# A change to a kernel

A Trainium2 kernel in Tile. Each change is traced through the code before it is run; then its result is given, and at the end why.

## The inputs

From the reference program:

~~~python
D_MODEL = 1024
BATCH = 1
SEQ = 1024
DEPTH = 1
MLSTM_HEADS = 4
MLSTM_WIDTH = D_MODEL
MLSTM_HEAD_DIM = MLSTM_WIDTH // MLSTM_HEADS
MLSTM_CHUNK = 128
CONV_WIDTH = 4
S5_WIDTH = D_MODEL // 2
S5_GROUP = 16
S5_GROUPS = S5_WIDTH // S5_GROUP
S5_STATE = 64
DT_MIN = 0.001
DT_MAX = 0.1
N_BRANCHES = 2
NORM_EPS = 1e-6
IN_TOTAL = 3 * MLSTM_WIDTH + 2 * MLSTM_HEADS + 2 * S5_WIDTH + N_BRANCHES * D_MODEL
kernel_name = "hybrid_mlstm_s5_gated_block"
_first_inputs = setup_inputs
_narrow_inputs = setup_inputs
~~~

The reference program's inputs, by name, type and shape:

~~~text
x: float32 [1, 1024, 1024]
norm_pre_g: float32 [1, 1024]
w_in: float32 [1, 1024, 6152]
conv_w: float32 [1, 4, 1024]
conv_b: float32 [1, 1024]
w_q: float32 [1, 4, 256, 256]
w_k: float32 [1, 4, 256, 256]
w_v: float32 [1, 4, 256, 256]
b_i: float32 [1, 4]
b_f: float32 [1, 4]
head_g: float32 [1, 1024]
skip_a: float32 [1, 1024]
w_a_out: float32 [1, 1024, 1024]
lam_re: float32 [1, 32, 64]
lam_im: float32 [1, 32, 64]
log_dt: float32 [1, 32]
B_re: float32 [1, 32, 64, 16]
B_im: float32 [1, 32, 64, 16]
C_re: float32 [1, 32, 16, 64]
C_im: float32 [1, 32, 16, 64]
D_skip: float32 [1, 32, 16]
w_glu: float32 [1, 512, 512]
b_glu: float32 [1, 512]
w_b_out: float32 [1, 512, 1024]
w_o: float32 [1, 1024, 1024]
norm_post_g: float32 [1, 1024]
~~~

## The kernel

This version passes the check below. Parts that the changes do not touch are left out, as marked.

~~~python
import math
from collections import deque
from contextlib import ExitStack
import concourse.bass as bass
import concourse.tile as tile
from concourse import mybir
from concourse._compat import with_exitstack
from concourse.masks import make_identity
F32 = mybir.dt.float32
F32R = mybir.dt.float32r
I32 = mybir.dt.int32
AF = mybir.ActivationFunctionType
ALU = mybir.AluOpType
PSUM = bass.MemoryType.PSUM
P = 128
L = 1024
D = 1024
KT = D // P
H = 4
DH = 256
NCH = 8
G = 32
GP = 16
NS = 64
NG = 16
TS = 8
DV = DH + 2
EPS = 1e-6
NEG = -1.0e30
OFF_U, OFF_Z, OFF_O, OFF_IF, OFF_UB, OFF_ZB, OFF_G = 0, 1024, 2048, 3072, 3080, 3592, 4104
@with_exitstack
def hybrid_block(ctx, tc, x, norm_pre_g, w_in, conv_w, conv_b, w_q, w_k, w_v, b_i, b_f, head_g,
# ... lines 33 to 36 left out
    V, A, PE, PL, SY = nc.vector, nc.scalar, nc.tensor, nc.gpsimd, nc.sync
    def sbpool(name, bufs=1):
        return tc.tile_pool(name=name, bufs=bufs, reuse_waits="tile")
    main = ctx.enter_context(sbpool("main"))
    wp = ctx.enter_context(sbpool("wp", 2))
    ps = ctx.enter_context(tc.tile_pool(name="ps", bufs=1, space=PSUM))
    def bank():
        return ps.tile([P, 512], F32, tag="pp", bufs=3, name="pp")
    def mbank():
        return ps.tile([P, 512], F32, tag="pm", bufs=5, name="pm")
    dscr = ctx.enter_context(tc.tile_pool(name="dscr", bufs=1, space=bass.MemoryType.DRAM))
    t1_d = dscr.tile([D, L], F32, name="t1_d")
    t2_d = dscr.tile([D, L], F32, name="t2_d")
    zb_d = dscr.tile([512, L], F32, name="zb_d")
    yg_d = dscr.tile([512, L], F32, name="yg_d")
    gb_d = dscr.tile([D, L], F32, name="gb_d")
    pa_d = dscr.tile([D, L], F32, name="pa_d")
    yh_d = dscr.tile([768, L], F32, name="yh_d")
    yl_d = dscr.tile([768, L], F32, name="yl_d")
    cs_d = dscr.tile([D, L], F32, name="cs_d")
    sz_d = dscr.tile([D, L], F32, name="sz_d")
    so_d = dscr.tile([L, D], F32, name="so_d")
    int_d = dscr.tile([32, P], F32, name="int_d")
    nm_d = dscr.tile([32, P], F32, name="nm_d")
    ident = main.tile([P, P], F32, name="ident")
    make_identity(nc, ident)
    halfm = main.tile([P, 8], F32, name="halfm")
    PL.memset(halfm, -0.5)
    pending = deque()
    def store(dst, src):
        pending.append(lambda: SY.dma_start(dst, src))
    stage2 = []
    def defer(f, n=1):
        stage2.append([n, f])
    def step2():
        old = list(stage2)
        stage2.clear()
        for n, f in old:
            if n > 1:
                stage2.append([n - 1, f])
            else:
                f()
    def flush2():
        while stage2:
            step2()
    def tick():
        while pending:
            pending.popleft()()
    xh = [main.tile([P, L], F32R, tag=f"xh{k}", name=f"xh{k}") for k in range(KT)]
    xl = [main.tile([P, L], F32R, tag=f"xl{k}", name=f"xl{k}") for k in range(KT)]
    def dma_w(parts, kt, ncol):
        step = max(1, 1056 // ncol)
        raws = []
        for k0 in range(0, kt, step):
            n = min(step, kt - k0)
            raw = wp.tile([P, n, ncol], F32, tag="wr", name="wr")
# ... lines 93 to 100 left out
    def split_w(kt, ncol, raws):
        wh = wp.tile([P, kt, ncol], F32R, tag="wh", name="wh")
        wl = wp.tile([P, kt, ncol], F32R, tag="wl", name="wl")
        for k0, n, raw in raws:
            A.activation(wh[:, k0:k0 + n, :], raw, AF.Copy)
            V.tensor_tensor(wl[:, k0:k0 + n, :], raw, wh[:, k0:k0 + n, :].bitcast(F32),
                            op=ALU.subtract)
        return wh, wl
# ... lines 109 to 111 left out
    ready = deque()
    def plan(key, parts, kt, ncol):
        order.append((key, parts, kt, ncol))
    def fetch():
        if order and not raw_q:
            key, parts, kt, ncol = order.popleft()
            raw_q.append((key, kt, ncol, dma_w(parts, kt, ncol)))
    def pump():
        if not ready:
            fetch()
            if raw_q:
                key, kt, ncol, raws = raw_q.popleft()
                ready.append((key, split_w(kt, ncol, raws)))
        pending.append(fetch)
    def take(key, ahead=True):
        pump()
        k, w = ready.popleft()
        assert k == key, (k, key)
        if ahead:
            pump()
        return w
    def win_piece(off, n=256):
        return [w0[:, off:off + n]]
    def dot3(o, lh, ll, rh, rl, k, first, last):
        PE.matmul(o, lh, rh, start=first, stop=False)
        PE.matmul(o, lh, rl, start=False, stop=False)
        PE.matmul(o, ll, rh, start=False, stop=last)
    def proj_cm(o, w, mcol, rh, rl, sl, ks=None, first=True, last=True):
        wh, wl = w
        ks = list(range(len(rh))) if ks is None else ks
        for i, k in enumerate(ks):
            dot3(o, wh[:, i, mcol:mcol + P], wl[:, i, mcol:mcol + P], rh[k][:, sl], rl[k][:, sl], k,
                 first and i == 0, last and i == len(ks) - 1)
    def proj_tm(o, lhs_h, lhs_l, w, c0, n, nk):
        wh, wl = w
        for k in range(nk):
            dot3(o, lhs_h(k), lhs_l(k), wh[:, k, c0:c0 + n], wl[:, k, c0:c0 + n], k, k == 0,
                 k == nk - 1)
    HS = [slice(0, 512), slice(512, 1024)]
    fillers = deque()
    def run(u):
        tick()
        pre, body = u
        if pre:
            pre()
        if fillers and fillers[0][0]:
            fillers[0][0]()
            fillers[0] = (None,) + fillers[0][1:]
        new = len(stage2)
        body()
        fresh = stage2[new:]
        del stage2[new:]
        step2()
        stage2.extend(fresh)
    def fill(n=1):
        for _ in range(n):
            if fillers:
                run(fillers.popleft())
    def unit(body, pre=None):
        return (pre, body)
    for i in range(1):
        plan(("g", i), win_piece(OFF_G + 256 * i), KT, 256)
    for i in range(2):
        plan(("ub", i), win_piece(OFF_UB + 256 * i), KT, 256)
    for i in range(1, 8):
        plan(("g", i), win_piece(OFF_G + 256 * i), KT, 256)
    for i in range(2):
        plan(("zb", i), win_piece(OFF_ZB + 256 * i), KT, 256)
    plan("glu", [w_glu[0]], 4, 512)
    for i in range(2):
        plan(("yb", i), [w_b_out[0][:, 512 * i:512 * i + 512]], 4, 512)
    for h in range(H):
        if h == 0:
            plan(("o", 0), [w0[:, OFF_O:OFF_O + 256], w0[:, OFF_IF:OFF_IF + 8]], KT, 264)
        else:
            plan(("z", h), win_piece(OFF_Z + DH * h), KT, 256)
            plan(("o", h), win_piece(OFF_O + DH * h), KT, 256)
        if h == 0:
            plan(("z", h), win_piece(OFF_Z + DH * h), KT, 256)
        plan(("u", h), win_piece(OFF_U + DH * h), KT, 256)
        plan(("qkv", h), [w_q[0, h], w_k[0, h], w_v[0, h]], 2, 768)
    for i in range(4):
        plan(("ya", i), [w_a_out[0][0:768, 256 * i:256 * i + 256]], 6, 256)
    plan("ya3", [w_a_out[0][768:1024, :]], 2, 1024)
    for i in range(4):
        plan(("wo", i), [w_o[0][:, 256 * i:256 * i + 256]], KT, 256)
    pa = ExitStack()
    gp_ = pa.enter_context(sbpool("gp", 3))
    prep = ExitStack()
    xp = prep.enter_context(sbpool("xp", 8))
    ssx = xp.tile([P, NCH], F32, tag="ssx", bufs=1, name="ssx")
    def load_x(t):
        xt = xp.tile([P, D], F32, tag="xt", name="xt")
        SY.dma_start(xt, x[0, t * P:(t + 1) * P, :])
        return xt
    def norm_x(t, xt):
        s = ssx[:, t:t + 1]
        jk = xp.tile([P, D], F32, tag="junk", bufs=2, name="junk")
        A.activation(jk, xt, AF.Square, accum_out=s)
        PL.tensor_scalar(s, s, 1.0 / D, EPS, op0=ALU.mult, op1=ALU.add)
        PL.tensor_tensor(s, s, halfm[:, 0:1], op=ALU.pow)
        V.tensor_scalar(xt, xt, s, None, op0=ALU.mult)
    def evac_x(hf, k, pt):
        A.activation(xh[k][:, HS[hf]], pt, AF.Copy, scale=gpre[:, k:k + 1])
        V.scalar_tensor_tensor(xl[k][:, HS[hf]], pt, gpre[:, k:k + 1],
                               xh[k][:, HS[hf]].bitcast(F32), op0=ALU.mult, op1=ALU.subtract)
    def trans_x(hf, k, xts):
        pt = mbank()
        for t in range(4):
            PE.transpose(pt[:, t * P:(t + 1) * P], xts[t][:, k * P:(k + 1) * P], ident)
        evac_x(hf, k, pt)
    def spill_tanh(o, dst):
        t = gp_.tile([P, 512], F32, tag="tg", bufs=3, name="tg")
        A.activation(t, o, AF.Tanh, scale=0.5)
        store(dst, t)
    cur = {}
    def g_unit(i, m, hf):
        if m == 0 and hf == 0:
            cur["g"] = take(("g", i))
        o = bank()
        proj_cm(o, cur["g"], m * P, xh, xl, HS[hf])
        ct = 2 * i + m
        dst = (t1_d if ct < 8 else t2_d)[(ct % 8) * P:(ct % 8 + 1) * P, HS[hf]]
        spill_tanh(o, dst)
    def zb_unit(i, m, hf):
        if m == 0 and hf == 0:
            cur["zb"] = take(("zb", i))
        o = bank()
        proj_cm(o, cur["zb"], m * P, xh, xl, HS[hf])
        t = gp_.tile([P, 512], F32, tag="tg", bufs=3, name="tg")
        A.activation(t, o, AF.Tanh, scale=0.5)
        V.scalar_tensor_tensor(t, t, 1.0, o, op0=ALU.add, op1=ALU.mult)
        ct = 2 * i + m
        store(zb_d[ct * P:(ct + 1) * P, HS[hf]], t)
    xts = [load_x(t) for t in range(4)]
    NPAR = 68
    prow = xp.tile([NPAR, P], F32, tag="prow", bufs=1, name="prow")
# ... lines 249 to 257 left out
    par = main.tile([P, NPAR], F32, name="par")
# ... lines 259 to 276 left out
    V.tensor_scalar(bgl, bgl, 0.5, None, op0=ALU.mult)
# ... lines 278 to 291 left out
    def b4k(name, shape, bufs=1, tag=None):
        return sp.tile(list(shape), F32, tag=tag or name, bufs=bufs, name=name)
    def ub_unit(pc, j):
        if j == 0:
            cur["ub"] = take(("ub", pc))
            for q in range(2):
                u0s[2 * pc + q] = b4k("u0", (P, 8, TS, NG), 4)
        o = bank()
        proj_tm(o[:, :256], lambda k: xh[k][:, j::TS], lambda k: xl[k][:, j::TS], cur["ub"], 0, 256,
                KT)
        for q in range(2):
            A.copy(u0s[2 * pc + q][:, :, j, :],
                   o[:, q * P:(q + 1) * P].rearrange("p (g m) -> p g m", m=NG))
    def ut_half(b, hb):
        if hb == 0:
            ut[b] = b4k("ut", (P, 8, P), 4)
        pt = mbank()
        for g in range(4):
            PE.transpose(pt[:, g * P:(g + 1) * P],
                         u0s[b][:, 4 * hb + g].rearrange("p j m -> p (j m)"), ident)
        A.copy(ut[b][:, 4 * hb:4 * hb + 4].rearrange("p g c -> p (g c)"), pt)
    ub_steps = deque((pc, j) for pc in range(2) for j in range(TS))
    def ubstep():
        if ub_steps:
            pc, j = ub_steps.popleft()
            run(unit(lambda: ub_unit(pc, j)))
            if pc and j % 2:
                ut_half(j // 4, j // 2 % 2)
    def small(name, shape=(P, GP)):
        return sp.tile(list(shape), F32, name=name, tag=name)
    prm = sp.tile([GP, 3, P], F32, name="prm", tag="w_i")
# ... lines 323 to 332 left out
    craw = sp.tile([P, 2, 2, P], F32, name="craw", tag="w_r")
# ... lines 334 to 344 left out
    pt = mbank()
# ... lines 346 to 350 left out
    pt = mbank()
# ... lines 352 to 359 left out
    ubstep()
    def tt(o, a, b, op):
        V.tensor_tensor(o, a, b, op=op)
    def mul(o, a, b):
        tt(o, a, b, ALU.mult)
# ... lines 365 to 373 left out
        V.tensor_scalar(w_, k_, 127.0, magic, op0=ALU.add, op1=ALU.add)
        V.tensor_scalar(w_.bitcast(I32), w_.bitcast(I32), 23, None, op0=ALU.logical_shift_left)
# ... lines 376 to 403 left out
    A.activation(hs, rr, AF.Sin, scale=0.5)
# ... lines 405 to 444 left out
    def bc(a, shape):
        return a.to_broadcast(shape)
    ubstep()
    cmul(pw_r[:, :, 2], pw_i[:, :, 2], a_r, a_i, a_r, a_i)
    for lo, n in ((2, 2), (4, 4)):
# ... lines 450 to 487 left out
        for hf in range(2):
# ... lines 489 to 491 left out
        for hf in range(2):
# ... lines 493 to 501 left out
        sh = [P, 4, TS, NG]
# ... lines 503 to 507 left out
        sh = [P, 4, 9, NG]
# ... lines 509 to 531 left out
    def s5_w(b):
        q = st[b]
        wt = b4k("wt", (P, 2, 4, P))
        for ri, w in enumerate(q["w"]):
            pt = mbank()
            for g in range(4):
                PE.transpose(pt[:, g * P:(g + 1) * P], w[:, g].rearrange("p s m -> p (s m)"), ident)
            A.copy(wt[:, ri].rearrange("p g c -> p (g c)"), pt)
        q["wt"] = wt
# ... lines 541 to 578 left out
        V.tensor_tensor_scan(zr, rf, zr, 0.0, op0=ALU.mult, op1=ALU.add)
        V.tensor_tensor_scan(zi, rf, zi, 0.0, op0=ALU.mult, op1=ALU.add)
# ... lines 581 to 614 left out
    def s5_out(b):
        ysb = st[b]["y"]
        yg = b4k("yg", (P, L), 4, "u0")
        for th_ in range(2):
            pt = mbank()
            for t in range(4):
                PE.transpose(pt[:, t * P:(t + 1) * P],
                             ysb[:, 4 * th_ + t].rearrange("p g n -> p (g n)"), ident)
            A.activation(yg.rearrange("p (c t) -> p t c", t=TS)[:, 4 * th_:4 * th_ + 4, :],
                         pt.rearrange("p (t c) -> p t c", t=4), AF.Gelu_apprx_tanh)
        store(yg_d[b * P:(b + 1) * P, :], yg)
# ... lines 626 to 655 left out
    for k in range(4):
        a = gq.tile([P, L], F32, name=f"yg{k}")
        SY.dma_start(a, yg_d[k * P:(k + 1) * P, :])
        hi = gq.tile([P, L], F32R, name=f"ygh{k}")
        lo = gq.tile([P, L], F32R, name=f"ygl{k}")
        A.activation(hi, a, AF.Copy)
        V.tensor_tensor(lo, a, hi.bitcast(F32), op=ALU.subtract)
# ... lines 663 to 665 left out
    ybh = [gq.tile([P, L], F32R, name=f"ybh{k}") for k in range(4)]
    ybl = [gq.tile([P, L], F32R, name=f"ybl{k}") for k in range(4)]
    aux = {}
    def load_aux(key, src):
        t = gq.tile([P, 512], F32, tag="aux", bufs=4, name="aux")
        SY.dma_start(t, src)
        aux[key] = t
    def glu_unit(m, hf):
        if m == 0 and hf == 0:
            cur["glu"] = take("glu")
        zt_ = aux.pop((0, m, hf))
        o = bank()
        proj_cm(o, cur["glu"], m * P, ygh, ygl, HS[hf])
        t = gp_.tile([P, 512], F32, tag="tg", bufs=3, name="tg")
        A.activation(t, o, AF.Tanh, scale=0.5, bias=bgl[:, m:m + 1])
        V.scalar_tensor_tensor(t, t, 1.0, yg[m][:, HS[hf]], op0=ALU.add, op1=ALU.mult)
        mul(t, t, zt_)
        A.activation(ybh[m][:, HS[hf]], t, AF.Copy)
        tt(ybl[m][:, HS[hf]], t, ybh[m][:, HS[hf]].bitcast(F32), ALU.subtract)
    def yb_unit(i, m, hf):
        if m == 0 and hf == 0:
            cur["yb"] = take(("yb", i))
        ct = 4 * i + m
        t2 = aux.pop((1, ct, hf))
        o = bank()
        proj_cm(o, cur["yb"], m * P, ybh, ybl, HS[hf])
        V.scalar_tensor_tensor(t2, t2, 1.0, o, op0=ALU.add, op1=ALU.mult)
        store(gb_d[ct * P:(ct + 1) * P, HS[hf]], t2)
    fill(2)
    tick()
    for hf in range(2):
        for m in range(4):
            fillers.append(unit(lambda m=m, hf=hf: glu_unit(m, hf),
                                lambda m=m, hf=hf: load_aux((0, m, hf), zb_d[m * P:(m + 1) * P, HS[hf]])))
    for i in range(2):
        for hf in range(2):
            for m in range(4):
                ct = 4 * i + m
                fillers.append(unit(lambda i=i, m=m, hf=hf: yb_unit(i, m, hf),
                                    lambda ct=ct, hf=hf: load_aux((1, ct, hf), t2_d[ct * P:(ct + 1) * P, HS[hf]])))
    while fillers:
        fill()
    tick()
    gl.close()
    pa.close()
    hb_ = ExitStack()
    hp = hb_.enter_context(sbpool("hp"))
    def ht(shape, name, bufs, dt_=F32):
        return hp.tile(list(shape), dt_, tag=name, bufs=bufs, name=name)
    def const(shape, name):
        return hp.tile(list(shape), F32, name=name, tag=name)
# ... lines 717 to 719 left out
    tri = const((P, P), "tri")
    PL.memset(tri, 1.0)
    PL.affine_select(tri, tri, pattern=[[1, P]], compare_op=ALU.is_ge, fill=0.0, base=0,
                     channel_multiplier=-1)
    msk = const((P, P), "msk")
    PL.memset(msk, 0.0)
    PL.affine_select(msk, msk, pattern=[[1, P]], compare_op=ALU.is_ge, fill=NEG, base=0,
                     channel_multiplier=-1)
    onc = const((P, 1), "onc")
    PL.memset(onc, 1.0)
    gall = const((P, 8, NCH), "gall")
    so = {}
    def o_unit(h, c):
        if c == 0:
            cur["o"] = take(("o", h))
        n = 264 if h == 0 else 256
        o = bank()
        cs = slice(c * P, (c + 1) * P)
        proj_tm(o[:, :n], lambda k: xh[k][:, cs], lambda k: xl[k][:, cs], cur["o"], 0, n, KT)
        t = ht((P, DH), "sow", 2)
        A.activation(t, o[:, :DH], AF.Tanh, scale=0.5)
        store(so_d[cs, h * DH:(h + 1) * DH], t)
        if h and c == NCH - 1:
            pump()
        if h == 0:
            tt(gall[:, :, c], o[:, 256:264], bif, ALU.add)
    aT = {}
    def gates_1():
        ig, fx = gall[:, 0:4, :].rearrange("p h c -> p (h c)"), gall[:, 4:8, :].rearrange("p h c -> p (h c)")
        ab, e, z, z2, pl, lf = (const((P, 32), n) for n in ("g_ab", "g_e", "g_z", "g_z2", "g_pl", "g_lf"))
        V.scalar_tensor_tensor(ab, fx, -1.0, fx, op0=ALU.mult, op1=ALU.max)
        A.activation(e, ab, AF.Exp, scale=-1.0)
        V.tensor_scalar(z, e, 2.0, None, op0=ALU.add)
        V.reciprocal(z, z)
# ... lines 754 to 760 left out
        V.tensor_scalar(lf, fx, 0.0, None, op0=ALU.min)
        V.scalar_tensor_tensor(lf, pl, -2.0, lf, op0=ALU.mult, op1=ALU.add)
        aT["lf"], aT["ig"] = lf, ig
    def gates_2():
        lf, ig = aT["lf"], aT["ig"]
        pb = mbank()
        PE.matmul(pb[:, 0:32], tri, lf, start=True, stop=True)
        b_t, a_t = const((P, 32), "g_b"), const((P, 32), "g_a")
        A.copy(b_t, pb[:, 0:32])
        tt(a_t, ig, b_t, ALU.subtract)
        aT["a"], aT["b"] = a_t, b_t
    def gates_3():
        lf, a_t = aT["lf"], aT["a"]
        p2 = mbank()
        PE.transpose(p2[:32, :P], a_t, ident)
        cm = ht((32, P), "hr", 5)
        at_ = ht((32, P), "hr", 5)
        V.tensor_copy(at_, p2[:32, :P])
        V.tensor_tensor_scan(cm, at_, at_, NEG, op0=ALU.max, op1=ALU.max)
        aT["cm"] = cm
    def gates_4():
        lf, cm = aT["lf"], aT["cm"]
        p3 = mbank()
        PE.transpose(p3[:1, 0:32], cm[:, P - 1:P], ident[:32, :32])
        p4 = mbank()
        PE.matmul(p4[:1, 0:32], onc, lf, start=True, stop=True)
        rows = const((1, 3, 32), "g_rows")
        V.tensor_copy(rows[:, 0, :], p3[:1, 0:32])
        V.tensor_copy(rows[:, 1, :], p4[:1, 0:32])
        PL.memset(rows[:, 2, :], NEG)
        for h in range(H):
            s = slice(8 * h, 8 * h + 7)
            V.tensor_tensor_scan(rows[:, 2, 8 * h + 1:8 * h + 8], rows[:, 0, s], rows[:, 1, s], NEG,
                                 op0=ALU.max, op1=ALU.add)
        aT["rows"] = rows
    def gates_5():
        rows, cm, b_t = aT["rows"], aT["cm"], aT["b"]
        p5 = mbank()
        PE.matmul(p5[:32, 0:1], rows[:, 2, :], onc[0:1, :], start=True, stop=True)
        mp = const((32, 1), "g_mp")
        V.tensor_copy(mp, p5[:32, 0:1])
        M = ht((32, P), "hr", 5)
        V.tensor_scalar(M, cm, mp, None, op0=ALU.max)
        it = ht((32, P), "hr", 5)
        A.activation(it, M, AF.Exp, scale=-1.0, bias=mp)
        SY.dma_start(int_d, it)
        nm = ht((32, P), "hr", 5)
        V.tensor_scalar(nm, M, -1.0, None, op0=ALU.mult)
        SY.dma_start(nm_d, nm)
        aT["M"] = M
    def gates_6():
        M, b_t = aT["M"], aT["b"]
        p6 = mbank()
        PE.transpose(p6[:, 0:32], M, ident[:32, :32])
        eb = const((P, 32), "g_eb")
        tt(eb, p6[:, 0:32], b_t, ALU.add)
        A.activation(eb, eb, AF.Exp, scale=-1.0)
        aT["E"] = eb
    dts, its = {}, {}
    def decay_load(h, q):
        r0 = 8 * h + 4 * q
        d_ = ht((P, 4, P), "dec", 3)
        SY.dma_start(d_, nm_d[r0:r0 + 4, :].partition_broadcast(P))
        i_ = ht((P, 4, P), "int", 3)
        SY.dma_start(i_, int_d[r0:r0 + 4, :].partition_broadcast(P))
        dts[h, q], its[h, q] = d_, i_
    def decay(h, q):
        r0 = 8 * h + 4 * q
        d_ = dts[h, q]
        tt(d_, d_, bc(msk.unsqueeze(1), [P, 4, P]), ALU.add)
        for c in range(4):
            A.activation(d_[:, c, :], d_[:, c, :], AF.Exp, bias=aT["a"][:, r0 + c:r0 + c + 1])
    csk, szt, uhl, chl = {}, {}, {}, {}
    halo = {}
    def u_unit(h, m, hf):
        if m == 0 and hf == 0:
            cur["u"] = take(("u", h), h == 0)
        o = bank()
        proj_cm(o, cur["u"], m * P, xh, xl, HS[hf])
        ct = 2 * h + m
        hi, lo = ht((P, 512), "hlh", 6, F32R), ht((P, 512), "hll", 6, F32R)
        A.activation(hi, o, AF.Copy)
        tt(lo, o, hi.bitcast(F32), ALU.subtract)
        uhl[h, m, hf] = (hi, lo)
        acc = ht((P, 512), "t2k", 5)
        A.activation(acc, o, AF.Identity, scale=cw[:, 3, ct:ct + 1], bias=cb[:, ct:ct + 1])
        if hf == 0:
            hl_ = ht((P, 4), "halo", 4)
            V.tensor_copy(hl_[:, 0:3], o[:, 509:512])
            halo[h, m] = hl_
        for j in (2, 1, 0):
            s = 3 - j
            V.scalar_tensor_tensor(acc[:, s:], o[:, :512 - s], cw[:, j, ct:ct + 1], acc[:, s:],
                                   op0=ALU.mult, op1=ALU.add)
            if hf == 1:
                V.scalar_tensor_tensor(acc[:, :s], halo[h, m][:, 3 - s:3], cw[:, j, ct:ct + 1],
                                       acc[:, :s], op0=ALU.mult, op1=ALU.add)
        defer(lambda: u_act(h, m, hf, acc), 2 if m and hf else 1)
    def u_act(h, m, hf, acc):
        ct = 2 * h + m
        t = ht((P, 512), "t2k", 5)
        A.activation(t, acc, AF.Tanh, scale=0.5)
        V.scalar_tensor_tensor(acc, t, 1.0, acc, op0=ALU.add, op1=ALU.mult)
        hi, lo = ht((P, 512), "hlh", 6, F32R), ht((P, 512), "hll", 6, F32R)
        A.activation(hi, acc, AF.Copy)
        tt(lo, acc, hi.bitcast(F32), ALU.subtract)
        chl[h, m, hf] = (hi, lo)
        cs_ = ht((P, 512), "t2k", 5)
        PL.tensor_scalar(cs_, acc, sk[:, ct:ct + 1], 0.0, op0=ALU.mult, op1=ALU.add)
        store(cs_d[ct * P:(ct + 1) * P, HS[hf]], cs_)
    def z_unit(h, m, hf):
        if m == 0 and hf == 0:
            cur["z"] = take(("z", h))
        o = bank()
        proj_cm(o, cur["z"], m * P, xh, xl, HS[hf])
        t = ht((P, 512), "t2k", 5)
        A.activation(t, o, AF.Tanh, scale=0.5)
        V.scalar_tensor_tensor(t, t, 1.0, o, op0=ALU.add, op1=ALU.mult)
        ct = 2 * h + m
        store(sz_d[ct * P:(ct + 1) * P, HS[hf]], t)
    qt, kt, vt = {}, {}, {}
    def v_unit(h, hf):
        if hf == 0:
            cur["qkv"] = take(("qkv", h), False)
        w = cur["qkv"]
        v_ = ht((P, 4, DV), "v", 2)
        PL.memset(v_[:, :, DH:DH + 1], 1.0)
        PL.memset(v_[:, :, DH + 1:DV], 0.0)
        for c in range(4):
            o = bank()
            cs = slice(c * P, (c + 1) * P)
            proj_tm(o[:, :DH], lambda k: uhl[h, k, hf][0][:, cs], lambda k: uhl[h, k, hf][1][:, cs],
                    w, 2 * DH, DH, 2)
            A.copy(v_[:, c, :DH], o[:, :DH])
        vt[h, hf] = v_
        if hf == 1:
            pump()
    def qk_unit(h, hf, which):
        w = cur["qkv"]
        r = ht((P, 2, 512), "qk"[which], 2)
        for m in range(2):
            o = bank()
            proj_cm(o, w, which * DH + m * P, [chl[h, k, hf][0] for k in range(2)],
                    [chl[h, k, hf][1] for k in range(2)], slice(0, 512))
            A.activation(r[:, m, :], o, AF.Copy, scale=0.5 if which == 0 else 0.5 / 16.0)
        (qt if which == 0 else kt)[h, hf] = r
    hst = {}
    def load_so(h, c):
        t = ht((P, DH), "so", 3)
        SY.dma_start(t, so_d[c * P:(c + 1) * P, h * DH:(h + 1) * DH])
        so[h, c] = t
    def load_cz(h, hf):
        for m in range(2):
            ct = 2 * h + m
            for dst, src in ((csk, cs_d), (szt, sz_d)):
                t = ht((P, 512), "cz", 4)
                SY.dma_start(t, src[ct * P:(ct + 1) * P, HS[hf]])
                dst[h, m, hf] = t
    def attn_a(h, c):
        hf, cl = c // 4, c % 4
        sl = slice(cl * P, (cl + 1) * P)
        q_, k_ = qt[h, hf], kt[h, hf]
        d_, i_ = dts[h, hf], its[h, hf]
        sc = mbank()
        for m in range(2):
            PE.matmul(sc[:, :P], k_[:, m, sl], q_[:, m, sl], start=m == 0, stop=m == 1)
        s_ = ht((P, P), "sT", 2)
        mul(s_, sc[:, :P], d_[:, cl, :])
        q2 = None
        if c > 0:
            q2 = ht((P, 2, P), "q2", 2)
            mul(q2, q_[:, :, sl], bc(i_[:, cl, :].unsqueeze(1), [P, 2, P]))
        ks_ = None
        if c < NCH - 1:
            pt = mbank()
            for m in range(2):
                PE.transpose(pt[:, m * P:(m + 1) * P], k_[:, m, sl], ident)
            ks_ = ht((P, DH), "ks", 2)
            A.activation(ks_, pt[:, :DH], AF.Copy, scale=d_[:, cl, P - 1:P])
        hst[h, c] = (s_, q2, ks_)
    ctm = {}
    def attn_b(h, c):
        hf, cl = c // 4, c % 4
        s_, q2, ks_ = hst.pop((h, c))
        v_ = vt[h, hf][:, cl, :]
        r = 8 * h + c
        if c < NCH - 1:
            new = ht((P, 2, DV), "ct", 2)
            for m in range(2):
                pc = mbank()
                PE.matmul(pc[:, :DV], ks_[:, m * P:(m + 1) * P], v_, start=True, stop=True)
                if c == 0:
                    A.copy(new[:, m, :], pc[:, :DV])
                else:
                    V.scalar_tensor_tensor(new[:, m, :], ctm["c"][:, m, :],
                                           its[h, hf][:, cl, P - 1:P], pc[:, :DV], op0=ALU.mult,
                                           op1=ALU.add)
        o = mbank()
        PE.matmul(o[:, :DV], s_, v_, start=True, stop=c == 0)
        if c > 0:
            for m in range(2):
                PE.matmul(o[:, :DV], q2[:, m, :], ctm["c"][:, m, :], start=False, stop=m == 1)
        if c < NCH - 1:
            ctm["c"] = new
        if cl == 0:
            hst["rd"] = ht((P, 4), "rd", 2)
            hst["ss"] = ht((P, 4), "ss", 2)
            hst["hr"] = []
        rd, ss = hst["rd"], hst["ss"]
        V.tensor_scalar(rd[:, cl:cl + 1], o[:, DH:DH + 1], -1.0, aT["E"][:, r:r + 1], op0=ALU.mult,
                        op1=ALU.max)
        tt(rd[:, cl:cl + 1], o[:, DH:DH + 1], rd[:, cl:cl + 1], ALU.max)
        V.reciprocal(rd[:, cl:cl + 1], rd[:, cl:cl + 1])
        hr = ht((P, DH), "hr", 5)
        V.scalar_tensor_tensor(hr, so.pop((h, c)), 1.0, o[:, :DH], op0=ALU.add, op1=ALU.mult)
        jk = ht((P, DH), "jk", 1)
        A.activation(jk, hr, AF.Square, scale=rd[:, cl:cl + 1], accum_out=ss[:, cl:cl + 1])
        hst["hr"].append(hr)
    yh, yl = {}, {}
    def attn_c(h, hf):
        rd, ss, hrs = hst["rd"], hst["ss"], hst["hr"]
        PL.tensor_scalar(ss, ss, 0.25 / DH, EPS, op0=ALU.mult, op1=ALU.add)
        PL.tensor_tensor(ss, ss, halfm[:, 0:4], op=ALU.pow)
        PL.tensor_tensor(ss, ss, rd, op=ALU.mult)
        for c in range(4):
            V.tensor_scalar(hrs[c], hrs[c], ss[:, c:c + 1], None, op0=ALU.mult)
        return hrs
    def attn_d(h, hf, hrs):
        ts_ = []
        for m in range(2):
            ct = 2 * h + m
            pt = mbank()
            for c in range(4):
                PE.transpose(pt[:, c * P:(c + 1) * P], hrs[c][:, m * P:(m + 1) * P], ident)
            t = ht((P, 512), "t2k", 5)
            V.scalar_tensor_tensor(t, pt, hg[:, ct:ct + 1], csk.pop((h, m, hf)), op0=ALU.mult,
                                   op1=ALU.add)
            mul(t, t, szt.pop((h, m, hf)))
            ts_.append(t)
        defer(lambda: attn_e(h, hf, ts_))
    def attn_e(h, hf, ts_):
        outs = []
        for m in range(2):
            ct = 2 * h + m
            if h < H - 1:
                outs.append((ht((P, 512), "t2k", 5, F32R), ts_[m].bitcast(F32R)))
            else:
                outs.append((yh[ct][:, HS[hf]], yl[ct][:, HS[hf]]))
            A.activation(outs[m][0], ts_[m], AF.Copy)
        for m in range(2):
            ct = 2 * h + m
            hi, lo = outs[m]
            tt(lo, ts_[m], hi.bitcast(F32), ALU.subtract)
            if h < H - 1:
                store(yh_d[ct * P:(ct + 1) * P, HS[hf]], hi.bitcast(F32))
                store(yl_d[ct * P:(ct + 1) * P, HS[hf]], lo.bitcast(F32))
    ysteps = deque()
    def alloc_y():
        for k in range(KT):
            yh[k] = main.tile([P, L], F32R, tag=f"xh{k}", name=f"yh{k}")
            yl[k] = main.tile([P, L], F32R, tag=f"xl{k}", name=f"yl{k}")
        ysteps.extend((k, hf) for hf in range(2) for k in range(6))
    def ystep(n):
        for _ in range(min(n, len(ysteps))):
            k, hf = ysteps.popleft()
            SY.dma_start(yh[k][:, HS[hf]].bitcast(F32), yh_d[k * P:(k + 1) * P, HS[hf]])
            SY.dma_start(yl[k][:, HS[hf]].bitcast(F32), yl_d[k * P:(k + 1) * P, HS[hf]])
    yaux = {}
    def ya_pre(ct, hf, pool=None):
        rs = slice(ct * P, (ct + 1) * P)
        pool, a, b, n = (hp, "hlh", "hll", 6) if pool is None else (pool, "ft", "fpa", 5)
        t1 = pool.tile([P, 512], F32, tag=a, bufs=n, name="y_t1")
        SY.dma_start(t1, t1_d[rs, HS[hf]])
        gb = pool.tile([P, 512], F32, tag=b, bufs=n, name="y_gb")
        SY.dma_start(gb, gb_d[rs, HS[hf]])
        yaux[ct, hf] = (t1, gb)
    def ya_unit(i, m, hf):
        if m == 0 and hf == 0:
            cur["ya"] = take(("ya", i), True)
        ct = 2 * i + m
        rs = slice(ct * P, (ct + 1) * P)
        t1, gb = yaux.pop((ct, hf))
        o = bank()
        proj_cm(o, cur["ya"], m * P, yh, yl, HS[hf], ks=list(range(6)))
        V.scalar_tensor_tensor(t1, t1, 1.0, o, op0=ALU.add, op1=ALU.mult)
        V.scalar_tensor_tensor(gb, gb, 0.25, t1, op0=ALU.mult, op1=ALU.add)
        store(pa_d[rs, HS[hf]], gb)
    def proj_units(h):
        us = []
        for hf in range(2):
            for m in range(2):
                us.append(lambda m=m, hf=hf: u_unit(h, m, hf))
        os_ = [lambda c=c: o_unit(h, c) for c in range(NCH)]
        zs = [lambda m=m, hf=hf: z_unit(h, m, hf) for hf in range(2) for m in range(2)]
        return us, os_, zs
    def qkv_units(h):
        r = []
        for hf in range(2):
            r.append(lambda hf=hf: v_unit(h, hf))
            r.append(lambda hf=hf: qk_unit(h, hf, 0))
            r.append(lambda hf=hf: qk_unit(h, hf, 1))
        return r
    us, os_, zs = proj_units(0)
    qs = qkv_units(0)
    for f in os_:
        run(unit(f))
    gates_1()
    seq = [(zs[0], None), (zs[1], gates_2), (zs[2], gates_3), (zs[3], gates_4), (us[0], gates_5),
           (us[1], gates_6), (us[2], None), (qs[0], None), (us[3], None), (qs[1], None),
           (qs[2], lambda: decay(0, 0))]
    for f, g in seq:
        run(unit(f))
        if g:
            g()
        if g is gates_6:
            decay_load(0, 0)
            decay_load(0, 1)
    for h in range(H):
        fillers.extend(unit(f) for f in qs[3:])
        if h < H - 1:
            us, os_, zs = proj_units(h + 1)
            qs = qkv_units(h + 1)
            late = [qs[0], us[3], qs[1], qs[2]]
            mix = zs + os_[:2] + us[:1] + os_[2:4] + us[1:2] + os_[4:] + us[2:3]
            fillers.extend(unit(f) for f in mix)
        else:
            alloc_y()
            late = []
            for i in range(3):
                for hf in range(2):
                    for m in range(2):
                        fillers.append(unit(lambda i=i, m=m, hf=hf: ya_unit(i, m, hf),
                                            lambda ct=2 * i + m, hf=hf: ya_pre(ct, hf)))
        load_so(h, 0)
        load_so(h, 1)
        ystep(3)
        fill(1)
        attn_a(h, 0)
        done = None
        for c in range(NCH):
            if c % 4 == 1:
                load_cz(h, c // 4)
            fill()
            ystep(3)
            if c < NCH - 1:
                attn_a(h, c + 1)
            attn_b(h, c)
            if c < NCH - 2:
                load_so(h, c + 2)
            if c % 4 == 3:
                done = attn_c(h, c // 4)
            if c % 4 == 2 and h < H - 1:
                decay_load(h + 1, c // 4)
            if c == 5 and h < H - 1:
                decay(h + 1, 0)
            if c == 1:
                decay(h, 1)
            if h < H - 1 or c % 2 == 0:
                fill()
            if c == 4:
                attn_d(h, 0, done)
        fill(2)
        attn_d(h, 1, done)
        for f in late:
            run(unit(f))
        while fillers:
            fill()
        tick()
    flush2()
    hb_.close()
    fp = ctx.enter_context(sbpool("fp"))
    gpo = fp.tile([P, D], F32, name="gpo")
# ... lines 1133 to 1135 left out
    def mg_pre(ct, hf):
        rs = slice(ct * P, (ct + 1) * P)
        t1 = fp.tile([P, 512], F32, tag="ft", bufs=5, name="ft")
        SY.dma_start(t1, t1_d[rs, HS[hf]])
        pr = fp.tile([P, 512], F32, tag="fpa", bufs=5, name="fpa")
        SY.dma_start(pr, pa_d[rs, HS[hf]])
        maux[ct, hf] = (t1, pr)
    def mg_unit(ct, hf):
        if ct == 0 and hf == 0:
            cur["ya3"] = take("ya3", False)
        t1, pr = maux.pop((ct, hf))
        o = bank()
        proj_cm(o, cur["ya3"], ct * P, yh, yl, HS[hf], ks=[6, 7])
        V.scalar_tensor_tensor(t1, t1, 1.0, o, op0=ALU.add, op1=ALU.mult)
        tt(t1, t1, pr, ALU.add)
        mh[ct, hf] = fp.tile([P, 512], F32R, name=f"mh{ct}{hf}")
        ml[ct, hf] = fp.tile([P, 512], F32R, name=f"ml{ct}{hf}")
        A.activation(mh[ct, hf], t1, AF.Copy)
        defer(lambda: tt(ml[ct, hf], t1, mh[ct, hf].bitcast(F32), ALU.subtract))
    ob, xres = {}, {}
    sso = fp.tile([P, NCH, 4], F32, name="sso")
    def wo_unit(i, t):
        if t == 0:
            cur["wo"] = take(("wo", i), i > 0)
        if i == 0:
            ob[t] = main.tile([P, D], F32, tag=f"xh{t}", name=f"ob{t}")
            xres[t] = main.tile([P, D], F32, tag=f"xl{t}", name=f"xr{t}")
        if i == 1:
            SY.dma_start(xres[t], x[0, t * P:(t + 1) * P, :])
        hf = t // 4
        sl = slice((t % 4) * P, (t % 4 + 1) * P)
        o = bank()
        proj_tm(o[:, :256], lambda k: mh[k, hf][:, sl], lambda k: ml[k, hf][:, sl], cur["wo"], 0, 256,
                KT)
        cs = slice(256 * i, 256 * (i + 1))
        jk = fp.tile([P, 256], F32, tag="fjk", bufs=2, name="fjk")
        A.activation(jk, o[:, :256], AF.Square, accum_out=sso[:, t, i:i + 1])
        mul(ob[t][:, cs], o[:, :256], gpo[:, cs])
        if i == 3:
            s = fp.tile([P, 1], F32, tag="fs", bufs=4, name="fs")
# ... lines 1176 to 1183 left out
    def mgf(ct, hf):
        fillers.append(unit(lambda: mg_unit(ct, hf), lambda: mg_pre(ct, hf)))
    def yaf(m, hf):
        fillers.append(unit(lambda: ya_unit(3, m, hf), lambda: ya_pre(6 + m, hf, fp)))
# ... lines 1188 to 1196 left out
    for ct in range(5, KT):
        mgf(ct, 0)
    for ct in range(KT):
# ... lines 1200 to 1213 left out
_INS = ["x", "norm_pre_g", "w_in", "conv_w", "conv_b", "w_q", "w_k", "w_v", "b_i", "b_f", "head_g",
        "skip_a", "w_a_out", "lam_re", "lam_im", "log_dt", "B_re", "B_im", "C_re", "C_im", "D_skip",
        "w_glu", "b_glu", "w_b_out", "w_o", "norm_post_g"]
_OUTS = [((1, 1024, 1024), "float32")]
def kernel(**inputs):
# ... lines 1219 to 1225 left out
    for name in _INS:
        a = _np.ascontiguousarray(inputs[name])
        arrays[f"in_{name}_dram"] = a
        args.append(nc.dram_tensor(f"in_{name}_dram", a.shape, _mybir.dt.from_np(a.dtype),
                                   kind="ExternalInput").ap())
    for i, (shape, dtype) in enumerate(_OUTS):
        d = _mybir.dt.from_np(_np.dtype(dtype))
        args.append(nc.dram_tensor(f"out_{i}_dram", shape, d, kind="ExternalOutput").ap())
# ... lines 1234 to 1238 left out
~~~

## The check

Each version is built for the chip and then run in the instruction-level simulator with its race detector on. The run must end, and the outputs must be finite and agree with the reference within bounds. A version can fail by a data race, a semaphore race, a deadlock, NaN or inf, wrong values, a read of memory that it has not written, or a refusal by the build. The simulator fills memory that was never written with NaN and refuses most reads of bytes that still belong to an earlier tile. Tile gives a tile its slot at its first write; tiles of one tag take their slots in the order in which the code first writes them, while other ready work may be reordered; a deadlock over slots is found when the kernel is built.

## Change 1, to the kernel above

~~~diff
--- before.py
+++ after.py
@@ -184,10 +184,8 @@
         if h == 0:
             plan(("o", 0), [w0[:, OFF_O:OFF_O + 256], w0[:, OFF_IF:OFF_IF + 8]], KT, 264)
         else:
-            plan(("z", h), win_piece(OFF_Z + DH * h), KT, 256)
             plan(("o", h), win_piece(OFF_O + DH * h), KT, 256)
-        if h == 0:
-            plan(("z", h), win_piece(OFF_Z + DH * h), KT, 256)
+        plan(("z", h), win_piece(OFF_Z + DH * h), KT, 256)
         plan(("u", h), win_piece(OFF_U + DH * h), KT, 256)
         plan(("qkv", h), [w_q[0, h], w_k[0, h], w_v[0, h]], 2, 768)
     for i in range(4):
@@ -731,7 +729,7 @@
     so = {}
     def o_unit(h, c):
         if c == 0:
-            cur["o"] = take(("o", h))
+            cur["o"] = take(("o", h), h == 0)
         n = 264 if h == 0 else 256
         o = bank()
         cs = slice(c * P, (c + 1) * P)
@@ -739,8 +737,6 @@
         t = ht((P, DH), "sow", 2)
         A.activation(t, o[:, :DH], AF.Tanh, scale=0.5)
         store(so_d[cs, h * DH:(h + 1) * DH], t)
-        if h and c == NCH - 1:
-            pump()
         if h == 0:
             tt(gall[:, :, c], o[:, 256:264], bif, ALU.add)
     aT = {}
@@ -819,9 +815,9 @@
     dts, its = {}, {}
     def decay_load(h, q):
         r0 = 8 * h + 4 * q
-        d_ = ht((P, 4, P), "dec", 3)
+        d_ = ht((P, 4, P), "dec", 2)
         SY.dma_start(d_, nm_d[r0:r0 + 4, :].partition_broadcast(P))
-        i_ = ht((P, 4, P), "int", 3)
+        i_ = ht((P, 4, P), "int", 2)
         SY.dma_start(i_, int_d[r0:r0 + 4, :].partition_broadcast(P))
         dts[h, q], its[h, q] = d_, i_
     def decay(h, q):
@@ -838,7 +834,7 @@
         o = bank()
         proj_cm(o, cur["u"], m * P, xh, xl, HS[hf])
         ct = 2 * h + m
-        hi, lo = ht((P, 512), "hlh", 6, F32R), ht((P, 512), "hll", 6, F32R)
+        hi, lo = ht((P, 512), "hlh", 5, F32R), ht((P, 512), "hll", 5, F32R)
         A.activation(hi, o, AF.Copy)
         tt(lo, o, hi.bitcast(F32), ALU.subtract)
         uhl[h, m, hf] = (hi, lo)
@@ -861,9 +857,9 @@
         t = ht((P, 512), "t2k", 5)
         A.activation(t, acc, AF.Tanh, scale=0.5)
         V.scalar_tensor_tensor(acc, t, 1.0, acc, op0=ALU.add, op1=ALU.mult)
-        hi, lo = ht((P, 512), "hlh", 6, F32R), ht((P, 512), "hll", 6, F32R)
+        hi, lo = ht((P, 512), "hlh", 5, F32R), ht((P, 512), "hll", 5, F32R)
         A.activation(hi, acc, AF.Copy)
-        tt(lo, acc, hi.bitcast(F32), ALU.subtract)
+        PL.tensor_tensor(lo, acc, hi.bitcast(F32), op=ALU.subtract)
         chl[h, m, hf] = (hi, lo)
         cs_ = ht((P, 512), "t2k", 5)
         PL.tensor_scalar(cs_, acc, sk[:, ct:ct + 1], 0.0, op0=ALU.mult, op1=ALU.add)
@@ -878,32 +874,38 @@
         V.scalar_tensor_tensor(t, t, 1.0, o, op0=ALU.add, op1=ALU.mult)
         ct = 2 * h + m
         store(sz_d[ct * P:(ct + 1) * P, HS[hf]], t)
+        if h and m and hf:
+            pump()
     qt, kt, vt = {}, {}, {}
     def v_unit(h, hf):
         if hf == 0:
             cur["qkv"] = take(("qkv", h), False)
         w = cur["qkv"]
-        v_ = ht((P, 4, DV), "v", 2)
-        PL.memset(v_[:, :, DH:DH + 1], 1.0)
-        PL.memset(v_[:, :, DH + 1:DV], 0.0)
-        for c in range(4):
+        vh, vl = ht((P, 4, DV), "vh", 2, F32R), ht((P, 4, DV), "vl", 2, F32R)
+        PL.memset(vh[:, :, DH:DH + 1].bitcast(F32), 1.0)
+        PL.memset(vh[:, :, DH + 1:DV].bitcast(F32), 0.0)
+        PL.memset(vl[:, :, DH:DV].bitcast(F32), 0.0)
+        for c in range(0, 4, 2):
             o = bank()
-            cs = slice(c * P, (c + 1) * P)
-            proj_tm(o[:, :DH], lambda k: uhl[h, k, hf][0][:, cs], lambda k: uhl[h, k, hf][1][:, cs],
-                    w, 2 * DH, DH, 2)
-            A.copy(v_[:, c, :DH], o[:, :DH])
-        vt[h, hf] = v_
-        if hf == 1:
-            pump()
+            for j in range(2):
+                cs = slice((c + j) * P, (c + j + 1) * P)
+                proj_tm(o[:, j * DH:(j + 1) * DH], lambda k: uhl[h, k, hf][0][:, cs],
+                        lambda k: uhl[h, k, hf][1][:, cs], w, 2 * DH, DH, 2)
+            o = o.rearrange("p (c d) -> p c d", c=2)
+            A.activation(vh[:, c:c + 2, :DH], o, AF.Copy)
+            tt(vl[:, c:c + 2, :DH], o, vh[:, c:c + 2, :DH].bitcast(F32), ALU.subtract)
+        vt[h, hf] = (vh, vl)
     def qk_unit(h, hf, which):
         w = cur["qkv"]
-        r = ht((P, 2, 512), "qk"[which], 2)
+        r = ht((P, 2, 512), "qk"[which], 1)
         for m in range(2):
             o = bank()
             proj_cm(o, w, which * DH + m * P, [chl[h, k, hf][0] for k in range(2)],
                     [chl[h, k, hf][1] for k in range(2)], slice(0, 512))
             A.activation(r[:, m, :], o, AF.Copy, scale=0.5 if which == 0 else 0.5 / 16.0)
         (qt if which == 0 else kt)[h, hf] = r
+        if which:
+            pump()
     hst = {}
     def load_so(h, c):
         t = ht((P, DH), "so", 3)
@@ -924,44 +926,59 @@
         sc = mbank()
         for m in range(2):
             PE.matmul(sc[:, :P], k_[:, m, sl], q_[:, m, sl], start=m == 0, stop=m == 1)
-        s_ = ht((P, P), "sT", 2)
+        s_, sh, sl_ = ht((P, P), "sT", 1), ht((P, P), "sTh", 2, F32R), ht((P, P), "sTl", 2, F32R)
         mul(s_, sc[:, :P], d_[:, cl, :])
-        q2 = None
+        qh = ql = ksh = ksl = None
         if c > 0:
-            q2 = ht((P, 2, P), "q2", 2)
+            q2 = ht((P, 2, P), "q2", 1)
+            qh, ql = ht((P, 2, P), "q2h", 2, F32R), ht((P, 2, P), "q2l", 2, F32R)
             mul(q2, q_[:, :, sl], bc(i_[:, cl, :].unsqueeze(1), [P, 2, P]))
-        ks_ = None
+        A.activation(sh, s_, AF.Copy)
         if c < NCH - 1:
             pt = mbank()
             for m in range(2):
                 PE.transpose(pt[:, m * P:(m + 1) * P], k_[:, m, sl], ident)
-            ks_ = ht((P, DH), "ks", 2)
-            A.activation(ks_, pt[:, :DH], AF.Copy, scale=d_[:, cl, P - 1:P])
-        hst[h, c] = (s_, q2, ks_)
+            ksh, ksl = ht((P, DH), "ksh", 2, F32R), ht((P, DH), "ksl", 2, F32R)
+            A.activation(ksh, pt[:, :DH], AF.Copy, scale=d_[:, cl, P - 1:P])
+        if c > 0:
+            A.activation(qh, q2, AF.Copy)
+        tt(sl_, s_, sh.bitcast(F32), ALU.subtract)
+        if c < NCH - 1:
+            V.scalar_tensor_tensor(ksl, pt[:, :DH], d_[:, cl, P - 1:P], ksh.bitcast(F32),
+                                   op0=ALU.mult, op1=ALU.subtract)
+        if c > 0:
+            tt(ql, q2, qh.bitcast(F32), ALU.subtract)
+        hst[h, c] = (sh, sl_, qh, ql, ksh, ksl)
     ctm = {}
     def attn_b(h, c):
         hf, cl = c // 4, c % 4
-        s_, q2, ks_ = hst.pop((h, c))
-        v_ = vt[h, hf][:, cl, :]
+        sh, sl_, qh, ql, ksh, ksl = hst.pop((h, c))
+        vh, vl = vt[h, hf][0][:, cl, :], vt[h, hf][1][:, cl, :]
         r = 8 * h + c
+        if c == 0:
+            ctm["f"] = ht((P, 2, DV), "ct", 1)
+        cf = ctm["f"]
         if c < NCH - 1:
-            new = ht((P, 2, DV), "ct", 2)
             for m in range(2):
                 pc = mbank()
-                PE.matmul(pc[:, :DV], ks_[:, m * P:(m + 1) * P], v_, start=True, stop=True)
+                ms = slice(m * P, (m + 1) * P)
+                dot3(pc[:, :DV], ksh[:, ms], ksl[:, ms], vh, vl, 0, True, True)
                 if c == 0:
-                    A.copy(new[:, m, :], pc[:, :DV])
+                    A.copy(cf[:, m, :], pc[:, :DV])
                 else:
-                    V.scalar_tensor_tensor(new[:, m, :], ctm["c"][:, m, :],
-                                           its[h, hf][:, cl, P - 1:P], pc[:, :DV], op0=ALU.mult,
-                                           op1=ALU.add)
+                    V.scalar_tensor_tensor(cf[:, m, :], cf[:, m, :], its[h, hf][:, cl, P - 1:P],
+                                           pc[:, :DV], op0=ALU.mult, op1=ALU.add)
         o = mbank()
-        PE.matmul(o[:, :DV], s_, v_, start=True, stop=c == 0)
+        dot3(o[:, :DV], sh, sl_, vh, vl, 0, True, c == 0)
         if c > 0:
+            ch_, cl_ = ctm["hl"]
             for m in range(2):
-                PE.matmul(o[:, :DV], q2[:, m, :], ctm["c"][:, m, :], start=False, stop=m == 1)
+                dot3(o[:, :DV], qh[:, m, :], ql[:, m, :], ch_[:, m, :], cl_[:, m, :], 0, False, m == 1)
         if c < NCH - 1:
-            ctm["c"] = new
+            ch_, cl_ = ht((P, 2, DV), "cth", 1, F32R), ht((P, 2, DV), "ctl", 1, F32R)
+            A.activation(ch_, cf, AF.Copy)
+            tt(cl_, cf, ch_.bitcast(F32), ALU.subtract)
+            ctm["hl"] = (ch_, cl_)
         if cl == 0:
             hst["rd"] = ht((P, 4), "rd", 2)
             hst["ss"] = ht((P, 4), "ss", 2)
@@ -972,9 +989,9 @@
         tt(rd[:, cl:cl + 1], o[:, DH:DH + 1], rd[:, cl:cl + 1], ALU.max)
         V.reciprocal(rd[:, cl:cl + 1], rd[:, cl:cl + 1])
         hr = ht((P, DH), "hr", 5)
-        V.scalar_tensor_tensor(hr, so.pop((h, c)), 1.0, o[:, :DH], op0=ALU.add, op1=ALU.mult)
-        jk = ht((P, DH), "jk", 1)
-        A.activation(jk, hr, AF.Square, scale=rd[:, cl:cl + 1], accum_out=ss[:, cl:cl + 1])
+        sg = so.pop((h, c))
+        V.scalar_tensor_tensor(hr, sg, 1.0, o[:, :DH], op0=ALU.add, op1=ALU.mult)
+        A.activation(sg, hr, AF.Square, scale=rd[:, cl:cl + 1], accum_out=ss[:, cl:cl + 1])
         hst["hr"].append(hr)
     yh, yl = {}, {}
     def attn_c(h, hf):
@@ -1028,7 +1045,7 @@
     yaux = {}
     def ya_pre(ct, hf, pool=None):
         rs = slice(ct * P, (ct + 1) * P)
-        pool, a, b, n = (hp, "hlh", "hll", 6) if pool is None else (pool, "ft", "fpa", 5)
+        pool, a, b, n = (hp, "hlh", "hll", 5) if pool is None else (pool, "ft", "fpa", 5)
         t1 = pool.tile([P, 512], F32, tag=a, bufs=n, name="y_t1")
         SY.dma_start(t1, t1_d[rs, HS[hf]])
         gb = pool.tile([P, 512], F32, tag=b, bufs=n, name="y_gb")
@@ -1036,7 +1053,7 @@
         yaux[ct, hf] = (t1, gb)
     def ya_unit(i, m, hf):
         if m == 0 and hf == 0:
-            cur["ya"] = take(("ya", i), True)
+            cur["ya"] = take(("ya", i), i > 0)
         ct = 2 * i + m
         rs = slice(ct * P, (ct + 1) * P)
         t1, gb = yaux.pop((ct, hf))
@@ -1076,13 +1093,16 @@
             decay_load(0, 0)
             decay_load(0, 1)
     for h in range(H):
-        fillers.extend(unit(f) for f in qs[3:])
+        fillers.append(unit(qs[3]))
+        qk1 = [unit(f) for f in qs[4:]]
         if h < H - 1:
             us, os_, zs = proj_units(h + 1)
             qs = qkv_units(h + 1)
             late = [qs[0], us[3], qs[1], qs[2]]
-            mix = zs + os_[:2] + us[:1] + os_[2:4] + us[1:2] + os_[4:] + us[2:3]
+            mix = os_ + [zs[0], zs[1], us[0], zs[2], us[1], zs[3], us[2]]
             fillers.extend(unit(f) for f in mix)
+            for f in reversed(qk1):
+                fillers.insert(6, f)
         else:
             alloc_y()
             late = []
@@ -1091,9 +1111,11 @@
                     for m in range(2):
                         fillers.append(unit(lambda i=i, m=m, hf=hf: ya_unit(i, m, hf),
                                             lambda ct=2 * i + m, hf=hf: ya_pre(ct, hf)))
+            for f in reversed(qk1):
+                fillers.insert(5, f)
         load_so(h, 0)
         load_so(h, 1)
-        ystep(3)
+        ystep(6)
         fill(1)
         attn_a(h, 0)
         done = None
@@ -1109,13 +1131,15 @@
                 load_so(h, c + 2)
             if c % 4 == 3:
                 done = attn_c(h, c // 4)
-            if c % 4 == 2 and h < H - 1:
+            if c % 4 == 3 and h < H - 1:
                 decay_load(h + 1, c // 4)
             if c == 5 and h < H - 1:
                 decay(h + 1, 0)
             if c == 1:
                 decay(h, 1)
-            if h < H - 1 or c % 2 == 0:
+            if c == 2:
+                fill(2)
+            elif c % 4 != 3 if h < H - 1 else c % 2 == 0:
                 fill()
             if c == 4:
                 attn_d(h, 0, done)
~~~

### Trace

1. Hunks in order.
 - Weight plan: "o" now precedes "z" for every h.
 - `o_unit`: take ahead only for h == 0, and its late `pump()` is dropped.
 - Tags "dec" and "int": 3 to 2.
 - Tags "hlh" and "hll": 6 to 5, and one subtract moves to `PL`.
 - `z_unit`: pumps at m = hf = 1 for h > 0.
 - `v_unit`: F32R tiles "vh"/"vl", two chunks per PSUM bank, no pump.
 - `qk_unit`: tags "q" and "k" 2 to 1, pump after k.
 - `attn_a`/`attn_b`: split operands (sTh, sTl, q2h, q2l, ksh, ksl, cth, ctl), "ct" 1; "jk" is replaced by the `so` tile.
 - `ya_pre`: 5 slots. `ya_unit`: ahead for i > 0.
 - Main loop: filler order, `ystep(6)`, `decay_load` at c % 4 == 3, new fill counts.

2. Weight order against the asserted key. For h ≥ 1 the takes run o0, z0, u0, v0, which is o, z, u, qkv and matches the plan. "wh" has two slots. k(h,0) pumps o(h+1) into u(h)'s slot, after u3. k(h,1) pumps z(h+1) into qkv(h)'s slot, after its last reader. z0's take pumps u into o's slot, with o7 already run. z3 pumps qkv into z's slot. For h = 0, `take(("u", h), h == 0)` pumps qkv after all z units. For h = 3, k(3,0) pumps ya0, k(3,1) pumps ya1 and ya1's take pumps ya2. Every slot's readers come earlier in the code, so no cycle arises here.

3. Are five "hlh" slots enough? First writes for one head (h ≥ 1; for h = 0 the order differs, with the same five) are uhl00, chl00, uhl10, chl10, uhl01, which makes five. The next, chl01, comes from `step2` after v0's body has read uhl00 and uhl10. uhl11 takes the other freed slot. chl11 is deferred by two units, so it follows k(h,0), which frees chl00 and chl10. At h = 3, four tiles are live when v1's run issues ya0's `ya_pre`, which takes the fifth. ya1's pre follows v1, which frees two. No waiting cycle.

4. Single "q"/"k" slots. For h < 3 the fillers become v1, o0..o4, q, k, o5... The `fill(1)` runs v1; c=0 runs o0 and o1; c=1 runs o2 and o3; c=2 runs o4, then `attn_a(h, 3)`, then `fill(2)` runs q and k. `attn_a(h, 3)` is the last reader of half 0 and `attn_a(h, 4)` comes at c=3, so each half is written between the right readers. For h = 3 the insertion at 5 gives v1, ya0..ya3, q, k, ya4..., and c=2 again reaches q and k in its `fill(2)`.

5. "dec"/"int" with two slots. `decay_load(h+1, 0)` at c=3 follows `attn_b(h, 3)`, the last reader of `its[h, 0]`; `decay(h+1, 0)` comes at c=5. `decay_load(h+1, 1)` at c=7 follows `attn_a(h, 7)`. Order holds.

6. The attention split. `cf` is first written at c=0 and updated in place; `ch_`/`cl_` are written after the `dot3` calls that read the older pair, so one slot suffices. `sg` is loaded, read, then overwritten by Square; its three slots rotate after that. In `v_unit` the second group's start clears the bank's written bits, which the PSUM page of the Trainium skill says leaves data alone; the first group is already finished. The last columns of vh and vl are set by memsets. GpSimd's added subtract touches only SBUF tiles.

7. Space in `hp`, bytes per partition. Growth: v +8256, sT +1536, q2 +3072, ks +2048, ct +2080 (2064 padded to a multiple of 32), sum 16992. Shrinkage: hlh/hll 4096, dec/int 4096, q/k 8192, jk 1024, sum 17408. The net is -416, so it fits if the version before did.

8. The y loads at h = 3. `ysteps.extend((k, hf) for hf in range(2) for k in range(6))` lists half 0 for k = 0..5, then half 1 for k = 0..5. `ystep(6)` issues items 0..5, all of half 0. v1 follows. At c=0, `fill()` runs ya0 = (i 0, hf 0, m 0), whose halves are loaded. `ystep(3)` then issues half 1 for k = 0, 1, 2, which makes nine. The extra fill at c=0 (`c % 2 == 0`) runs ya1 = (0, hf 0, m 1), also served.

9. Which filler comes at c=1, and are its loads issued? The append nest is `for i`, `for hf`, `for m`, so ya2 is (i 0, hf 1, m 0). The c=1 trip calls `fill()` before `ystep(3)`. `run` calls the body at once, and the body does `proj_cm(o, cur["ya"], m * P, yh, yl, HS[hf], ks=list(range(6)))`. It therefore reads `yh[k][:, 512:1024]` and `yl[k][:, 512:1024]` for k = 0..5. Only k = 0, 1, 2 have been written in that half; k = 3, 4, 5 are issued by the `ystep(3)` that stands after this `fill()`.

10. Could anything else supply those bytes? For k < 6, `attn_e` writes `yh` only when h = 3, and then only ct 6 and 7. `ya_pre` loads t1 and gb alone. `alloc_y` writes nothing. In the earlier order, q and k occupied the two c=0 fills, so ya2 ran at c=2 after twelve loads; `ystep(6)` plus one `ystep(3)` gives only nine. The tiles yh[3..5] got their slots from their half-0 writes, over the old xh3..xh5. Columns 512 to 1023 therefore still hold xh data when the matmul reads them. A later write can only be ordered after this read, since dependencies follow code order. Hence no schedule repairs it.

11. Remaining places. The order of h = 2's half-1 stores before the loads is kept by `tick` and DRAM tile tracking. The remaining ya units run from c=2 on, after all twelve loads. ya3 is first reached in c=2's `fill()`, after c=1's `ystep`, and is served.

12. Weighing. No slot cycle, key mismatch or space excess was found. The certain fault is ya2 at h = 3, c = 1, reading the unloaded second halves of yh[3..5] and yl[3..5], still the bytes of the earlier xh and xl tiles. The simulator is expected to refuse that read; wrong values would be the fallback reading if it let them through.

Verdict before the run: it reads memory that it has not written, or goes out of bounds (chance of passing: 4 in 100).

### Result

The version read memory that it had not written, or went out of bounds.

~~~text
RuntimeError: Attempt to read data for sbuf tensor yh3_8070 (id: 985) accessed memory that's potentially conflicting with
  - xh3_91 (line 85, id: 11)
~~~

## Trying a fix

Step 9 found it: at h = 3, c = 1, ya2 is (0, hf 1, m 0) and reads half 1 of k = 0..5 after nine loads. `yh3_8070` is the first unloaded tile; `xh3_91`, line 85, is the old owner. Issuing nine loads up front makes twelve before c = 1.

~~~diff
--- before.py
+++ after.py
@@ -1116,5 +1116,5 @@
         load_so(h, 0)
         load_so(h, 1)
-        ystep(6)
+        ystep(9)
         fill(1)
         attn_a(h, 0)
~~~

The new count gives nine loads before v1 and twelve after c = 0's `ystep(3)`, so ya2 finds both halves of `yh` and `yl` written. For h < 3 `ysteps` is empty. The half-1 stores of h = 2 are issued by its closing `tick()`, and the last xh readers precede it. No tile or byte is added. What remains is a second fault hidden in the reordered weights or slots. Chance of passing: 85 in 100.

The patched version passed the check.

In the patched code all twelve items precede c = 1's `fill()` in code order; no chip ran it. One sentence of the try needs correcting: the half-1 stores of h = 2 do not wait for its closing `tick()`. `attn_e` queues them after the body of the first `late` unit, and the `tick()` that opens the run of the second issues them, which is still before the y loads. It cures the fault and adds no tile. It gives up pacing: three more pairs of y loads are queued before `attn_a(3, 0)`, and the `ystep(3)` calls from c = 1 on have nothing left to issue. Moving `ystep(3)` ahead of the first `fill()` in the loop would also give twelve in time; that was not run.

## Why change 1 failed

The deciding rule is that most reads of bytes that still belong to an earlier tile are refused, this matmul's among them, which the stated check and the message give. That a later-issued write cannot serve an earlier read comes from the code's order. Before the change, ya2 ran in c = 2's second fill, after the twelfth load.

On a chip (not run) the matmul would multiply leftover xh and xl values, so results would be wrong: the code settles that.

The trace in hindsight. Steps 8, 9 and 10 decided it, and they hold. The refusal came in the run, so the build had found no slot cycle. The patched version, which keeps the rest of the change, settles the slot and space doubts of steps 2 to 7 for simulator and build only.

To carry over. When a change reorders work units or alters fill counts, recount for each consumer trip how many loads a separately paced queue has issued before it, in code order, down to the half and tile read.
